# Sub-layer norm of the attention heads: mean square by split F32R matmuls, inverse root by Sqrt and a Vector reciprocal

A Trainium2 kernel in raw Bass, reviewed for correctness before it was run.

## The reference

~~~python
import math
import jax, jax.numpy as jnp
from jax import lax
import numpy as np
D_MODEL = 1024
BATCH = 1
SEQ = 512
DEPTH = 2
CHUNK = 64
N_MIXERS = 4
Q_BLOCK = 128
EPS = 1e-6
SUBLN_EPS = 1e-5
NEG = -1e30
N_BUCKETS = 32
MAX_DISTANCE = 128
N_ATT_HEADS = 8
DA_HEADS = N_ATT_HEADS
DA_DIM = D_MODEL // (2 * DA_HEADS)
DA_VDIM = 2 * DA_DIM
CONV_WIDTH = 31
SA_HEADS = N_ATT_HEADS
SA_DIM = D_MODEL // SA_HEADS
SA_LATENT = 256
IDX_HEADS = 8
IDX_DIM = 64
TOPK_MAX = 256
SA_QBLOCK = 64
SA_IN = D_MODEL + SA_LATENT + IDX_HEADS * IDX_DIM + IDX_DIM + IDX_HEADS
SG_CHUNK = 128
SG_WIDTH = 2 * D_MODEL
SG_GROUPS = 8
FFN_DIM = 2816
FFN_CONV = 3
kernel_name = "hybrid_streaming_interleaved_trunk"
def _n_of_kind(m):
    return len(range(m, DEPTH, N_MIXERS))
def rmsnorm(x, g, eps=EPS):
    x32 = x.astype(jnp.float32)
    y = x32 * lax.rsqrt(jnp.mean(x32 * x32, axis=-1, keepdims=True) + eps) * g.astype(jnp.float32)
    return y.astype(x.dtype)
def layernorm(x, g, b, eps=EPS):
    x32 = x.astype(jnp.float32)
    mu = jnp.mean(x32, axis=-1, keepdims=True)
    var = jnp.mean(jnp.square(x32 - mu), axis=-1, keepdims=True)
    y = (x32 - mu) * lax.rsqrt(var + eps) * g.astype(jnp.float32) + b.astype(jnp.float32)
    return y.astype(x.dtype)
def causal_dwconv(x, w):
    k = w.shape[0]
    return lax.conv_general_dilated(
        x, w[:, None, :].astype(x.dtype), window_strides=(1,), padding=[(k - 1, 0)],
        dimension_numbers=('NWC', 'WIO', 'NWC'), feature_group_count=x.shape[-1])
def rel_bucket(rel):
    nb = N_BUCKETS // 2
    max_exact = nb // 2
    ret = jnp.where(rel > 0, nb, 0)
    n = jnp.abs(rel)
    nf = jnp.maximum(n, 1).astype(jnp.float32)
    large = max_exact + (jnp.log(nf / max_exact) / math.log(MAX_DISTANCE / max_exact)
                         * (nb - max_exact)).astype(jnp.int32)
    large = jnp.minimum(large, nb - 1)
    return ret + jnp.where(n < max_exact, n, large)
def diff_attention(h, w_in, lam, subln_g, w_out, rel_table, lambda_init):
    B, S, _ = h.shape
    qkv = h @ w_in
    q, k, v = jnp.split(qkv, 3, axis=-1)
    q = q.reshape(B, S, DA_HEADS, 2, DA_DIM)
    k = k.reshape(B, S, DA_HEADS, 2, DA_DIM)
    v = v.reshape(B, S, DA_HEADS, DA_VDIM)
    lam32 = lam.astype(jnp.float32)
    lam_full = (jnp.exp(jnp.sum(lam32[0] * lam32[1])) - jnp.exp(jnp.sum(lam32[2] * lam32[3]))
                + lambda_init)
    nb = S // Q_BLOCK
    qb = q.reshape(B, nb, Q_BLOCK, DA_HEADS, 2, DA_DIM).swapaxes(0, 1)
    k_pos = jnp.arange(S)
    table = rel_table.astype(jnp.float32)
    scale = DA_DIM ** -0.5
    def block(args):
        qi, bi = args
        q_pos = bi * Q_BLOCK + jnp.arange(Q_BLOCK)
        logits = jnp.einsum('bqhmd,bkhmd->bhmqk', qi, k,
                            preferred_element_type=jnp.float32) * scale
        bias = table[rel_bucket(k_pos[None, :] - q_pos[:, None])].transpose(2, 0, 1)
        mask = (k_pos[None, :] // CHUNK) <= (q_pos[:, None] // CHUNK)
        logits = jnp.where(mask, logits + bias[:, None], NEG)
        p = jax.nn.softmax(logits, axis=-1)
        p = (p[:, :, 0] - lam_full * p[:, :, 1]).astype(v.dtype)
        return jnp.einsum('bhqk,bkhd->bqhd', p, v)
    o = lax.map(block, (qb, jnp.arange(nb)))
    o = o.swapaxes(0, 1).reshape(B, S, DA_HEADS, DA_VDIM)
    o = rmsnorm(o, subln_g, SUBLN_EPS) * (1.0 - lambda_init)
    return o.reshape(B, S, D_MODEL) @ w_out
def conformer_conv(h, w_pw1, b_pw1, w_dw, b_dw, ln_g, ln_b, w_pw2, b_pw2):
    a = h @ w_pw1 + b_pw1
    a = a[..., :D_MODEL] * jax.nn.sigmoid(a[..., D_MODEL:])
    a = causal_dwconv(a, w_dw) + b_dw
    a = jax.nn.silu(layernorm(a, ln_g, ln_b))
    return a @ w_pw2 + b_pw2
def sparse_attention(h, w_in, kv_g, w_uk, w_uv, w_out, rel_table):
    B, S, _ = h.shape
    proj = h @ w_in
    o1 = D_MODEL
    o2 = o1 + SA_LATENT
    o3 = o2 + IDX_HEADS * IDX_DIM
    o4 = o3 + IDX_DIM
    q = proj[..., :o1].reshape(B, S, SA_HEADS, SA_DIM)
    ckv = rmsnorm(proj[..., o1:o2], kv_g)
    iq = proj[..., o2:o3].reshape(B, S, IDX_HEADS, IDX_DIM) * (IDX_DIM ** -0.5)
    ik = proj[..., o3:o4]
    iw = proj[..., o4:] * (IDX_HEADS ** -0.5)
    q_lat = jnp.einsum('bshd,chd->bshc', q, w_uk) * (SA_DIM ** -0.5)
    topk = min(TOPK_MAX, S // 4)
    nb = S // SA_QBLOCK
    ql_b = q_lat.reshape(B, nb, SA_QBLOCK, SA_HEADS, SA_LATENT).swapaxes(0, 1)
    iq_b = iq.reshape(B, nb, SA_QBLOCK, IDX_HEADS, IDX_DIM).swapaxes(0, 1)
    iw_b = iw.reshape(B, nb, SA_QBLOCK, IDX_HEADS).swapaxes(0, 1)
    k_pos = jnp.arange(S)
    table = rel_table.astype(jnp.float32)
    def block(args):
        ql, iqb, iwb, bi = args
        q_pos = bi * SA_QBLOCK + jnp.arange(SA_QBLOCK)
        vis = (k_pos[None, :] // CHUNK) <= (q_pos[:, None] // CHUNK)
        rel = jax.nn.relu(jnp.einsum('bqhd,bkd->bqhk', iqb, ik,
                                     preferred_element_type=jnp.float32))
        score = jnp.einsum('bqhk,bqh->bqk', rel, iwb.astype(jnp.float32))
        score = jnp.where(vis[None], score, -jnp.inf)
        _, idx = lax.top_k(score, topk)
        c_sel = jax.vmap(lambda cb, ib: cb[ib])(ckv, idx)
        logits = jnp.einsum('bqhc,bqkc->bhqk', ql, c_sel, preferred_element_type=jnp.float32)
        bias = table[rel_bucket(idx - q_pos[None, :, None])].transpose(0, 3, 1, 2)
        valid = (idx // CHUNK) <= (q_pos[None, :, None] // CHUNK)
        logits = jnp.where(valid[:, None], logits + bias, NEG)
        p = jax.nn.softmax(logits, axis=-1).astype(c_sel.dtype)
        return jnp.einsum('bhqk,bqkc->bqhc', p, c_sel)
    o_lat = lax.map(block, (ql_b, iq_b, iw_b, jnp.arange(nb)))
    o_lat = o_lat.swapaxes(0, 1).reshape(B, S, SA_HEADS, SA_LATENT)
    o = jnp.einsum('bshc,chd->bshd', o_lat, w_uv).reshape(B, S, D_MODEL)
    return o @ w_out
def spatial_gating(h, w_in, b_in, ln_g, ln_b, w_s, b_s, w_out, b_out):
    B, S, _ = h.shape
    a = jax.nn.gelu(h @ w_in + b_in)
    u, v = jnp.split(a, 2, axis=-1)
    v = layernorm(v, ln_g, ln_b)
    n = S // SG_CHUNK
    v = v.reshape(B, n, SG_CHUNK, SG_GROUPS, SG_WIDTH // SG_GROUPS)
    tril = jnp.tril(jnp.ones((SG_CHUNK, SG_CHUNK), dtype=w_s.dtype))
    sv = jnp.einsum('gts,bnsgc->bntgc', w_s * tril, v) + b_s.T[None, None, :, :, None]
    return (u * sv.reshape(B, S, SG_WIDTH)) @ w_out + b_out
def conv_ffn(h, w_up, w_dw, b_dw, w_down):
    a = causal_dwconv(h @ w_up, w_dw) + b_dw
    g, val = jnp.split(a, 2, axis=-1)
    return (jax.nn.silu(g) * val) @ w_down
def setup_inputs(seed: int = 0) -> dict:
    key = jax.random.key(seed)
    ks = iter(jax.random.split(key, 64))
    D = D_MODEL
    nA, nB, nC, nD = _n_of_kind(0), _n_of_kind(1), _n_of_kind(2), _n_of_kind(3)
    def nrm(shape, scale):
        return jax.random.normal(next(ks), shape, jnp.float32) * scale
    def gain(shape):
        return 1.0 + nrm(shape, 0.02)
    return {
        "x": nrm((BATCH, SEQ, D), 1.0),
        "c": nrm((BATCH, D), 1.0),
        "rel_table": nrm((N_BUCKETS, N_ATT_HEADS), 0.5),
        "ada_w": nrm((DEPTH, D, 6 * D), 0.5 * D ** -0.5),
        "ada_b": nrm((DEPTH, 6 * D), 0.02),
        "norm_g": gain((DEPTH, 2, D)),
        "final_g": gain((D,)),
        "da_w_in": nrm((nA, D, 3 * D), D ** -0.5),
        "da_lam": nrm((nA, 4, DA_DIM), 0.1),
        "da_subln_g": gain((nA, DA_VDIM)),
        "da_w_out": nrm((nA, D, D), D ** -0.5),
        "cv_w_pw1": nrm((nB, D, 2 * D), D ** -0.5),
        "cv_b_pw1": nrm((nB, 2 * D), 0.02),
        "cv_w_dw": nrm((nB, CONV_WIDTH, D), CONV_WIDTH ** -0.5),
        "cv_b_dw": nrm((nB, D), 0.02),
        "cv_ln_g": gain((nB, D)),
        "cv_ln_b": nrm((nB, D), 0.02),
        "cv_w_pw2": nrm((nB, D, D), D ** -0.5),
        "cv_b_pw2": nrm((nB, D), 0.02),
        "sa_w_in": nrm((nC, D, SA_IN), D ** -0.5),
        "sa_kv_g": gain((nC, SA_LATENT)),
        "sa_w_uk": nrm((nC, SA_LATENT, SA_HEADS, SA_DIM), SA_LATENT ** -0.5),
        "sa_w_uv": nrm((nC, SA_LATENT, SA_HEADS, SA_DIM), SA_LATENT ** -0.5),
        "sa_w_out": nrm((nC, D, D), D ** -0.5),
        "sg_w_in": nrm((nD, D, 2 * SG_WIDTH), D ** -0.5),
        "sg_b_in": nrm((nD, 2 * SG_WIDTH), 0.02),
        "sg_ln_g": gain((nD, SG_WIDTH)),
        "sg_ln_b": nrm((nD, SG_WIDTH), 0.02),
        "sg_w_s": nrm((nD, SG_GROUPS, SG_CHUNK, SG_CHUNK), SG_CHUNK ** -0.5),
        "sg_b_s": gain((nD, SG_GROUPS, SG_CHUNK)),
        "sg_w_out": nrm((nD, SG_WIDTH, D), SG_WIDTH ** -0.5),
        "sg_b_out": nrm((nD, D), 0.02),
        "ff_w_up": nrm((DEPTH, D, 2 * FFN_DIM), D ** -0.5),
        "ff_w_dw": nrm((DEPTH, FFN_CONV, 2 * FFN_DIM), FFN_CONV ** -0.5),
        "ff_b_dw": nrm((DEPTH, 2 * FFN_DIM), 0.02),
        "ff_w_down": nrm((DEPTH, FFN_DIM, D), FFN_DIM ** -0.5),
    }
def reference(x, c, rel_table, ada_w, ada_b, norm_g, final_g,
              da_w_in, da_lam, da_subln_g, da_w_out,
              cv_w_pw1, cv_b_pw1, cv_w_dw, cv_b_dw, cv_ln_g, cv_ln_b, cv_w_pw2, cv_b_pw2,
              sa_w_in, sa_kv_g, sa_w_uk, sa_w_uv, sa_w_out,
              sg_w_in, sg_b_in, sg_ln_g, sg_ln_b, sg_w_s, sg_b_s, sg_w_out, sg_b_out,
              ff_w_up, ff_w_dw, ff_b_dw, ff_w_down):
    c_act = jax.nn.silu(c)
    for layer in range(DEPTH):
        kind = layer % N_MIXERS
        j = layer // N_MIXERS
        mod = c_act @ ada_w[layer] + ada_b[layer]
        sh1, sc1, g1, sh2, sc2, g2 = jnp.split(mod, 6, axis=-1)
        h = rmsnorm(x, norm_g[layer, 0]) * (1.0 + sc1[:, None]) + sh1[:, None]
        if kind == 0:
            lambda_init = 0.8 - 0.6 * math.exp(-0.3 * layer)
            y = diff_attention(h, da_w_in[j], da_lam[j], da_subln_g[j], da_w_out[j],
                               rel_table, lambda_init)
        elif kind == 1:
            y = conformer_conv(h, cv_w_pw1[j], cv_b_pw1[j], cv_w_dw[j], cv_b_dw[j],
                               cv_ln_g[j], cv_ln_b[j], cv_w_pw2[j], cv_b_pw2[j])
        elif kind == 2:
            y = sparse_attention(h, sa_w_in[j], sa_kv_g[j], sa_w_uk[j], sa_w_uv[j],
                                 sa_w_out[j], rel_table)
        else:
            y = spatial_gating(h, sg_w_in[j], sg_b_in[j], sg_ln_g[j], sg_ln_b[j],
                               sg_w_s[j], sg_b_s[j], sg_w_out[j], sg_b_out[j])
        x = x + g1[:, None] * y
        h = rmsnorm(x, norm_g[layer, 1]) * (1.0 + sc2[:, None]) + sh2[:, None]
        x = x + g2[:, None] * conv_ffn(h, ff_w_up[layer], ff_w_dw[layer], ff_b_dw[layer],
                                       ff_w_down[layer])
    return rmsnorm(x, final_g)
_drawn_inputs = setup_inputs
def setup_inputs(seed=0):
    import zlib
    import numpy as np
    out = dict(_drawn_inputs(seed))
    spreads = {}
    factors = {'norm_g': 5.105,
     'final_g': 7.322,
     'da_lam': 2.879,
     'da_subln_g': 8.0,
     'cv_b_pw1': 36.584,
     'cv_b_dw': 28.242,
     'cv_ln_g': 64.0,
     'cv_ln_b': 64.0,
     'cv_b_pw2': 51.321,
     'ff_b_dw': 7.171}
    for name, (base, spread) in spreads.items():
        noise = np.random.default_rng([zlib.crc32(name.encode()), seed]).standard_normal(out[name].shape)
        drawn = base * np.exp(spread * noise) if base else spread * noise
        out[name] = __import__('jax').numpy.asarray(drawn.astype(out[name].dtype))
    for name, factor in factors.items():
        out[name] = (out[name] * factor).astype(out[name].dtype)
    return out
~~~

## The kernel before

This version passed the check below.

Parts that the change does not touch are left out, as marked.

~~~python
from contextlib import ExitStack
from math import exp
import numpy as np
import concourse.bass as bass
from concourse import mybir
F32 = mybir.dt.float32
F32R = mybir.dt.float32r
ALU = mybir.AluOpType
ACT = mybir.ActivationFunctionType
P = 128
D = 1024
S = 512
DK = D // P
HEADS = 8
HD = D // (2 * HEADS)
QT = S // P
CHUNK = 64
FF = 2816
FM = FF // P
TAPS = 31
N_BUCKETS = 32
EPS = 1e-6
SUBLN_EPS = 1e-5
LAMBDA_INIT = 0.8 - 0.6 * exp(0.0)
NEG = -1e30
HUGE = 3e38
KEYS_BACK = S - 1
RELS = KEYS_BACK + P
RELS_PAD = 640
DOWN_K = (8, 7, 7)
TRI = (0, 1, 3, 6, 10)
COPIES = 16
PARAMS = {}
PARAM_COLS = 0
# ... lines 35 to 47 left out
HEAD = Phase(0, 0, 3, HEADS)
OUT = HEAD.after(2, DK // 2)
# ... lines 50 to 58 left out
SQ_ORDER = (4, 5, 0, 1, 2, 3, 6, 7)
EARLY = 4
FIRST_AT = (0, DK, DK // 2, DK + DK // 2)
MID = 5
LATE = 7
MID_CH, LATE_CH = 12, 12 + MID
SHIFT = (0, 24, 48, 72)
GATE = (16, 40, 64, 88)
HI_AT = (0, 2 * DK, 3 * DK, 5 * DK)
POOL_TAPS, PE_TAPS = 7, 4
MORE_PE_TAPS = {6: 2, 7: 5}
def pe_taps_of(t):
    return PE_TAPS + MORE_PE_TAPS.get(t, 0)
PRODS = POOL_TAPS
SHIFT_TILES = 3
class Count:
    def __init__(self):
        self.start, self.step, self.i, self.n = 0, 0, 0, 0
    def body(self, i):
        self.i, self.n = i, 0
    def loop(self, step):
        self.start, self.n, self.step = self.start + self.n, 0, step
    def tick(self):
        self.n += 1
        return 1
    def now(self, back=0):
        v = self.start + self.n - back
        return v + self.i * self.step if self.step else v
# ... lines 87 to 90 left out
def trunk(nc, w_tiles, ada_w, params, x_in, consts, table, lam, scratch, out):
    with ExitStack() as ctx:
        cursor = [(nc.sbuf_base + 63) // 64 * 64]
        def at(name, shape, dtype, offset):
            return nc.alloc_sbuf_tensor_at(name, shape, dtype, offset=offset)
        offset_of = {}
# ... lines 97 to 100 left out
            return t
        def sem(name):
            return ctx.enter_context(nc.semaphore(name))
        x = sb("x", [P, DK, S])
        prm = sb("prm", [P, PARAM_COLS])
        mod = sb("mod", [P, 96])
        gain = sb("gain", [P, 4, DK])
        small = sb("small", [P, 64])
        cact = sb("cact", [P, DK])
        gated_bias = sb("gated_bias", [P, DK])
        ident = sb("ident", [P, P])
        ones = sb("ones", [P, P])
        big = cursor[0]
        a_hi = sb("a_hi", [P, FM, S], F32R)
        a_lo = sb("a_lo", [P, FM, S], F32R)
        end = cursor[0]
        w_raw = sb("w_raw", [P, 2, DK, P])
        w_hi = sb("w_hi", [P, 6, DK, P], F32R)
        w_lo = sb("w_lo", [P, 6, DK, P], F32R)
        h_base = cursor[0]
        h_hi = sb("h_hi", [P, DK, S], F32R)
        h_lo = sb("h_lo", [P, DK, S], F32R)
        pad_g = sb("pad_g", [P, S + 2])
        pad_v = sb("pad_v", [P, S + 2])
        tmp0 = sb("tmp0", [P, S])
# ... lines 126 to 138 left out
        v_hi = sb("v_hi", [P, QT, P], F32R)
        v_lo = sb("v_lo", [P, QT, P], F32R)
        bias = sb("bias", [P, HEADS, S])
        z = sb("z", [P, 2 * P * TRI[QT]])
        pt_hi = sb("pt_hi", [P, QT, S], F32R)
        pt_lo = sb("pt_lo", [P, QT, S], F32R)
        ada_buf = sb("ada_buf", [P, 2, 2, S])
        o_base = cursor[0]
        o_t = sb("o_t", [P, HEADS, S])
        assert cursor[0] <= end
        acc = at("acc", [P, S], F32, offset_of["pad_g"])
        o_sq = at("o_sq", [P, S], F32, offset_of["pad_v"])
        tables = at("tables", [P, RELS_PAD + P], F32, o_base)
        onehot, mask = tables[0:N_BUCKETS, 0:RELS_PAD], tables[:, RELS_PAD:RELS_PAD + P]
        o_at = o_base + 4 * (RELS_PAD + P)
        v_even = at("v_even", [P, S], F32, offset_of["v_hi"])
        v_odd = at("v_odd", [P, S], F32, offset_of["v_lo"])
        tab = at("tab", [N_BUCKETS, P], F32, o_at)
        rel_rows = at("rel_rows", [P, RELS_PAD], F32, o_at + 4 * P)
        lam_t = at("lam_t", [P, 4, HD], F32, o_at + 4 * P + 4 * RELS_PAD)
        lam_p = at("lam_p", [P, 2, HD], F32, o_at + 4 * P + 4 * RELS_PAD + 16 * HD)
        first_sums = (acc[:], v_t[:], v_even[:], v_odd[:])
        piece_bytes = 4 * 2 * S
        homes_of_pieces = [offset_of["ada_buf"] + piece_bytes * n for n in range(2)]
        homes_of_pieces += [offset_of[t] + piece_bytes * (2 + n) for t in ("h_hi", "h_lo") for n in range(2)]
# ... lines 164 to 182 left out
        psum = ctx.enter_context(nc.psum_tensor("psum", [P, 8, S], F32))
        SC, PT, OB = 3, 5, 7
        FIRST_TURNS, FIRST_SQ, FIRST_SUM, FIRST_OUT, TABLE_AT = (4, 5), 4, 5, 3, 6
        WARM = 3
        def turn(n, m):
            return psum[:, 4 + m % 3] if n else psum[:, FIRST_TURNS[m % 2]]
        ACC_B, ACC_A, TAPS_PE, SHIFT_AT = 4, 5, 6, 7
        SUM_AT, SQ_AT = 0, 1
        DELTA_AT, RSTD_AT, SILU_AT = 4, 5, 6
        params_in, consts_in = sem("params_in"), sem("consts_in")
        x_landed = [sem(f"x_landed{n}") for n in range(4)]
        raw_landed = [sem("raw_landed0"), sem("raw_landed1")]
        ada_first_landed = [sem(f"ada_first_landed{n}") for n in range(16)]
        lam_in, first_sum = sem("lam_in"), sem("first_sum")
        ada_landed = [sem(f"ada_landed{n}") for n in range(2)]
        ada_mid_landed = [sem(f"ada_mid_landed{n}") for n in range(2)]
        ada_late_landed = [sem(f"ada_late_landed{n}") for n in range(4)]
        rel_out, rel_back, store = sem("rel_out"), sem("rel_back"), sem("store")
        ones_ready = sem("ones_ready")
        pool_mean = sem("pool_mean")
        mask_done = sem("mask_done")
        lo_done = sem("lo_done")
        bias_ready = sem("bias_ready")
        pool_conv = sem("pool_conv")
        hi_done = sem("hi_done")
        act_setup = sem("act_setup")
        sq_ready = sem("sq_ready")
        log_ready = sem("log_ready")
        rms_ready = sem("rms_ready")
        h_hi_ready = sem("h_hi_ready")
        qk_hi, v_copied, v_hi_done = sem("qk_hi"), sem("v_copied"), sem("v_hi_done")
        exps = sem("exps")
        pt_hi_done = sem("pt_hi_done")
        o_copied, o_squared, ms_read, o_inv = sem("o_copied"), sem("o_squared"), sem("ms_read"), sem("o_inv")
        pad_ready, silu_done, a_hi_done = sem("pad_ready"), sem("silu_done"), sem("a_hi_done")
        acc_started, merged = sem("acc_started"), sem("merged")
        sig_ready, prod_ready = sem("sig_ready"), sem("prod_ready")
        diag_ready = sem("diag_ready")
        delta_copied = sem("delta_copied")
        devsq_ready, ln_rstd, ln_silu = sem("devsq_ready"), sem("ln_rstd"), sem("ln_silu")
        used = sem("used")
        ada_mm = sem("ada_mm")
        q_done, k_done, sc_done, pt_done = sem("q_done"), sem("k_done"), sem("sc_done"), sem("pt_done")
        o_done, ms_done, ysum_mm, dsq_mm = sem("o_done"), sem("ms_done"), sem("ysum_mm"), sem("dsq_mm")
        dve_step = sem("dve_step")
        dve_setup = sem("dve_setup")
# ... lines 229 to 243 left out
                return prm[:, PARAMS[name] + n:PARAMS[name] + n + 1]
            return prm[:, bass.ds(n + PARAMS[name], 1)]
        def mcol(n):
            return mod[:, n:n + 1] if isinstance(n, int) else mod[:, bass.ds(n, 1)]
        def tile_of(t, n):
            return t[:, n, :] if isinstance(n, int) else t[:, bass.ds(n, 1), :].rearrange("p o s -> p (o s)")
        def f(t):
            return t.bitcast(F32)
        def lin(i, base, step):
            return base + step * i if isinstance(i, int) else i * step + base
        def piece(t, n):
            return t[n] if isinstance(n, int) else t[bass.ds(n, 1)].rearrange("o p n -> p (o n)")
        EPS5, NEG_LAM, SUB_G, EPS6, LSUM, LEXP, TABLE = 0, 1, 2, 3, 4, 6, 50
        GATE_COL = 40
        NM, SM, RS = 8, 16, 24
        def sm(n, k=1):
            return small[:, n:n + k]
        def slot_of(ph, i, l):
            pg = ph.per_group
            if ph is OUT and isinstance(i, int) and i == 1 and l < 2:
                return 2 + 3 * l
            return 3 * (l // pg) + l % pg
        def z_of(i, mp):
            w = P * (i + 1)
            at_ = 2 * P * TRI[i] + mp * w
# ... lines 269 to 271 left out
        FIRST_COL = S // 2
# ... lines 273 to 281 left out
        PE_PARTS = ((1, 3, 5), (1, 5), (), (0, 1, 2, 3))
# ... lines 283 to 383 left out
        def _(pool):
            nc.gpsimd.memset(ones[:], 1.0).then_inc(ones_ready, 1)
            def lo_tile(ph, i, l):
                pg = ph.per_group
                pool.wait_ge(hi_done, lin(i, ph.tile + l + 1, 2 * pg))
                slot, k = slot_of(ph, i, l), ph.chunks(l % pg)
                nc.gpsimd.tensor_tensor(w_lo[:, slot, 0:k], w_raw[:, (ph.tile + l) % 2, 0:k],
                                        f(w_hi[:, slot, 0:k]), ALU.subtract).then_inc(lo_done, 1)
            def conv_part(i, c):
                pool.wait_ge(prod_ready, lin(i, POOL_TAPS * c + 2, 2 * POOL_TAPS))
# ... lines 394 to 402 left out
            def bias_copy(g, par):
                nc.gpsimd.tensor_copy(tmps[par][:], tile_of(bias, g)).then_inc(bias_ready, 1)
            def mask_add(h):
                nc.gpsimd.tensor_tensor(bias[:, h, S - P:S], bias[:, h, S - P:S], mask, ALU.add)\
# ... lines 407 to 446 left out
            for m in range(DK // 2, DK):
                nc.gpsimd.tensor_tensor(y[:, m], y[:, m], delta[:], ALU.subtract).then_inc(pool_mean, 1)
            for l in range(4):
                lo_tile(PW2, 1, l)
# ... lines 451 to 455 left out
        def _(act):
            act.dma_start(tab[:].rearrange("b (n h) -> b n h", h=HEADS),
                          bass.AP(table.tensor, 0, [[HEADS, N_BUCKETS], [0, COPIES], [1, HEADS]])).then_inc(consts_in, 16)
            act.wait_ge(params_in, 16)
            nc.scalar.activation(cact[:], prm[:, PARAMS["c"]:PARAMS["c"] + DK], ACT.Silu).then_inc(act_setup, 1)
            def split_tile(ph, i, l):
                pg = ph.per_group
                t = ph.tile + l
                act.wait_ge(raw_landed[t % 2], lin(i, 16 * (t // 2 + 1), 16 * pg))
                slot, k = slot_of(ph, i, l), ph.chunks(l % pg)
                nc.scalar.activation(w_hi[:, slot, 0:k], w_raw[:, t % 2, 0:k], ACT.Copy).then_inc(hi_done, 1)
            def slots_free(ph, i, c):
                act.wait_ge(used, lin(i, ph.group + c - 1, 2))
            def split_group(ph, i, c):
                slots_free(ph, i, c)
                for j in range(ph.per_group):
                    split_tile(ph, i, ph.per_group * c + j)
            def load_table(function):
                nc.scalar.activation(sm(TABLE), ones[:, 0:1], function)
            def inverse_rms(n):
                act.wait_ge(sq_added, DK * (n + 1))
                nc.scalar.activation(rms[:], psum[:, OB], ACT.Ln, bias=sm(EPS6), scale=1.0 / D).then_inc(log_ready, 1)
                act.wait_ge(log_ready, n + 1 if n < 3 else n + 2)
                nc.scalar.activation(psum[:, OB], rms[:], ACT.Exp, scale=-0.5).then_inc(rms_ready, 1)
            for m in range(DK):
                act.wait_ge(x_landed[m // 2], 16)
                if m >= 3:
                    act.wait_ge(sq_added, m - 1)
                nc.scalar.activation(tmps[m % 2][:] if m else psum[:, FIRST_SQ], x[:, m], ACT.Square)\
                  .then_inc(sq_ready, 1)
            act.wait_ge(ones_ready, 1)
            load_table(ACT.Ln)
            split_tile(HEAD, 0, 0)
            act.wait_ge(first_sum, 1)
            act.wait_ge(dve_step, 2)
            nc.scalar.activation(rms[:], psum[:, OB], ACT.Ln, bias=sm(EPS6), scale=1.0 / D).then_inc(log_ready, 1)
            act.wait_ge(log_ready, 1)
            nc.scalar.activation(psum[:, OB], rms[:], ACT.Exp, scale=-0.5).then_inc(rms_ready, 1)
            split_tile(HEAD, 0, 1)
            def hi_of_h(n, m):
                act.wait_ge(t_ready, 8 * n + m + 1)
                nc.scalar.activation(h_hi[:, m], turn(n, m), ACT.Identity,
                                     bias=mod[:, SHIFT[n] + m:SHIFT[n] + m + 1]).then_inc(h_hi_ready, 1)
            def rel_rows_out():
                act.wait_ge(pt_done, 1)
                nc.scalar.activation(rel_rows[:, 0:S], psum[:, TABLE_AT], ACT.Copy).then_inc(pt_read, 1)
                act.wait_ge(pt_done, 2)
                nc.scalar.activation(rel_rows[:, S:RELS_PAD], psum[:, 2, 0:RELS_PAD - S], ACT.Copy)\
# ... lines 504 to 506 left out
            hi_of_h(0, 0)
            split_tile(HEAD, 0, 2)
            hi_of_h(0, 1)
            rel_rows_out()
            for m in range(2, DK // 2):
                hi_of_h(0, m)
            for l in range(3, 5):
                split_tile(HEAD, 0, l)
            act.wait_ge(dve_setup, 1)
            nc.scalar.activation(sm(LEXP, 2), sm(LSUM, 2), ACT.Exp).then_inc(ms_read, 1)
            for m in range(DK // 2, DK):
                hi_of_h(0, m)
            def norm_act(n, then=None):
                inverse_rms(n)
                if n == 4:
                    return
                for m in range(DK):
                    hi_of_h(n, m)
                    if m == 2:
                        slots_free(then, 0, 1)
                    if m in (2, 4):
                        split_tile(then, 0, then.per_group + (m - 2) // 2)
            def qk_hi_of(it, c, par):
                act.wait_ge(q_done, lin(it, c + 1, 2))
                nc.scalar.activation(q_hi[:, par], psum[:, 0], ACT.Copy, scale=HD ** -0.5).then_inc(qk_hi, 1)
                act.wait_ge(k_done, lin(it, c + 1, 2))
                nc.scalar.activation(k_hi[:, par], psum[:, 1], ACT.Copy).then_inc(qk_hi, 1)
            qk_hi_of(0, 0, 0)
            split_tile(HEAD, 0, 5)
            def copy_v(it, c):
                act.wait_ge(used, lin(it, c + 1, 2))
                nc.scalar.activation(v_t[:], psum[:, 2], ACT.Copy).then_inc(v_copied, 1)
            def o_high(m):
                act.wait_ge(o_normed, m + 2)
                nc.scalar.activation(h_hi[:, m], o_t[:, m], ACT.Copy).then_inc(h_hi_ready, 1)
            def attend_act(it, c, splits, next_qk, highs=False):
                def exp_of(i, mp):
# ... lines 544 to 547 left out
                    nc.scalar.activation(to, z_of(i, mp), ACT.Exp, bias=sm(NM + 2 * i + mp), scale=-1.0,
                                         accum_out=sm(SM + 2 * i + mp)).then_inc(exps, 1)
                def pt_hi_of(i):
                    act.wait_ge(pt_done, lin(it, PT0 + 5 * c + 2 + i, 10))
                    nc.scalar.activation(pt_hi[:, 0:i + 1, P * i:P * (i + 1)],
                                         psum[:, PT + (i + 1) % 2, 0:P * (i + 1)].rearrange("p (j q) -> p j q", q=P),
                                         ACT.Copy).then_inc(pt_hi_done, 1)
                def high(m):
                    if highs and m + EARLY < HEADS - 1:
# ... lines 557 to 562 left out
                nc.scalar.activation(v_hi[:].rearrange("p j d -> p (j d)"), psum[:, PT],
                                     ACT.Copy).then_inc(v_hi_done, 1)
                high(1)
                if splits:
# ... lines 567 to 582 left out
                if splits:
                    split_tile(*splits.pop(0))
                pt_hi_of(2)
                if next_qk:
                    qk_hi_of(*next_qk)
                pt_hi_of(3)
                if highs:
                    for l in range(2):
                        split_tile(OUT, 1, l)
                act.wait_ge(o_done, lin(it, c + 1, 2))
                nc.scalar.activation(tile_of(o_t, lin(it, c, 2)), psum[:, OB], ACT.Copy).then_inc(o_copied, 1)
                act.wait_ge(o_normed, lin(it, c + 1, 2))
                nc.scalar.activation(o_sq[:], psum[:, OB], ACT.Square).then_inc(o_squared, 1)
                if next_qk:
                    copy_v(it, c + 1)
                for m in range(EARLY if isinstance(it, int) and c == 0 else 0):
                    o_high(m)
                load_table(ACT.Ln)
                act.wait_ge(ms_done, lin(it, c + 1, 2))
                nc.scalar.activation(o_sq[:], psum[:, OB], ACT.Ln, bias=sm(EPS5),
                                     scale=1.0 / (2 * HD)).then_inc(ms_read, 1)
                act.wait_ge(ms_read, lin(it, c + 2, 2))
                nc.scalar.activation(o_sq[:], o_sq[:], ACT.Exp, scale=-0.5).then_inc(o_inv, 1)
            copy_v(0, 0)
            with act.Fori(0, 3) as it:
                attend_act(it, 0, [(HEAD_FROM_2, it, j) for j in range(3)], (it, 1, 1))
                attend_act(it, 1, [(HEAD_FROM_2, it, 3 + j) for j in range(3)], (it + 1, 0, 0))
            attend_act(3, 0, [(OUT, 0, 0), (OUT, 0, 1)], (3, 1, 1))
            attend_act(3, 1, [(OUT, 0, 2), (OUT, 0, 3)], None, highs=True)
            o_high(HEADS - 1)
            def squares(i, c, base, per_group):
                for j in range(per_group):
                    n = per_group * c + j
                    act.wait_ge(x_done, lin(i, base + n + 1, 2 * per_group))
                    act.wait_ge(sq_added, lin(i, base + DK + n - 1, 2 * per_group))
                    nc.scalar.activation(tmps[n % 2][:], tile_of(x, lin(i, n, 2 * per_group)),
                                         ACT.Square).then_inc(sq_ready, 1)
            def residual_phase(ph, then, base, per_group):
                if ph.bodies == 2:
# ... lines 622 to 636 left out
            def up_phase(ph, then, layer):
                def group(i, c, nxt):
# ... lines 639 to 643 left out
                    nc.scalar.activation(taps_g[c], psum[:, 2 * c], ACT.Identity, bias=w[3],
                                         scale=w[2]).then_inc(pad_ready, 1)
                    nc.scalar.activation(taps_v[c], psum[:, 2 * c + 1], ACT.Identity, bias=w[7],
                                         scale=w[6]).then_inc(pad_ready, 1)
                    slots_free(nxt[0], nxt[1], nxt[2])
                    split_tile(nxt[0], nxt[1], nxt[0].per_group * nxt[2])
# ... lines 650 to 652 left out
                    act.wait_ge(gated, lin(i, FM * layer + c + 1, 2))
                    nc.scalar.activation(tile_of(a_hi, m), psum[:, 2 * c], ACT.Copy).then_inc(a_hi_done, 1)
                    for j in range(2, nxt[0].per_group):
                        split_tile(nxt[0], nxt[1], nxt[0].per_group * nxt[2] + j)
# ... lines 657 to 670 left out
            def conv_group(i, c, nxt, beside=()):
# ... lines 672 to 674 left out
                nc.scalar.activation(sig[:], psum[:, 2 * c + 1], ACT.Sigmoid,
                                     bias=col("b_pw1", lin(i, DK + c, 2))).then_inc(sig_ready, 1)
                t, last = 2 * i + c, 2 * i + c == DK - 1
                if not last:
# ... lines 679 to 687 left out
                for n, bank in enumerate((ACC_A, ACC_B) if t < DK // 2 else (ACC_A,)):
                    tap = TAPS - 1 - n
                    nc.scalar.activation(psum[:, bank], u_pad[:, c, tap:tap + S], ACT.Copy,
                                         scale=col("w_dw", TAPS * t + tap)).then_inc(acc_started, 1)
                for n in range(POOL_TAPS):
                    b = POOL_TAPS * c + n
# ... lines 694 to 696 left out
                    if n == 0:
                        nc.scalar.activation(prod[:, b % PRODS], u_pad[:, c, n:n + S], ACT.Identity,
                                             bias=col("b_dw", lin(i, c, 2)), scale=tap).then_inc(prod_ready, 1)
                    else:
                        nc.scalar.activation(prod[:, b % PRODS], u_pad[:, c, n:n + S], ACT.Copy,
# ... lines 702 to 745 left out
        def _(pe):
# ... lines 747 to 790 left out
            def stay_warm(n, bank=TABLE_AT):
                with pe.Fori(0, n):
                    nc.tensor.matmul(psum[:, bank, 0:P], ones[:], ones[:], start=True, stop=True)
            pe.wait_ge(ones_ready, 1)
            stay_warm(14)
            pe.wait_ge(act_setup, 1)
            first_parts(0)
            pe.wait_ge(sq_added, DK)
            nc.tensor.matmul(psum[:, OB], ones[:], rms[:], start=True, stop=True).then_inc(first_sum, 1)
            stay_warm(6)
            first_product(0)
# ... lines 802 to 807 left out
            nc.tensor.matmul(psum[:, 2, 0:RELS_PAD - S], tab[:], onehot[:, S:RELS_PAD],
                             start=True, stop=True).then_inc(pt_done, 1)
            stay_warm(2, FIRST_OUT)
            def first_qk(k):
# ... lines 812 to 852 left out
                    if k == DK - 1:
                        k_last.then_inc(k_done, 1)
                    for step in steps.get(k, ()):
                        step()
                weights_ready(ph, i2, cc, 3)
                pe.wait_ge(v_copied, h)
                for k in range(DK):
                    v_last = mm3(psum[:, 2], 3 * cc + 2, k, h_hi[:, k], h_lo[:, k], k == 0, k == DK - 1)
                    if k == DK - 1:
                        v_last.then_inc(used, 1)
                    for step in steps.get(DK + k, ()):
                        step()
            def attention_steps(it, c):
                def scores(i):
                    w = P * (i + 1)
                    if i == 0:
                        pe.wait_ge(qk_lo, lin(it, 2 * c + 2, 4))
                    for mp in range(2):
                        pe.wait_ge(sc_read, lin(it, SC0 + 8 * c + 2 * i + mp - 1, 16))
                        rows = slice(HD * mp, HD * (mp + 1))
                        q = [t[rows, c, P * i:P * (i + 1)] for t in (q_hi, q_lo)]
                        k = [t[rows, c, 0:w] for t in (k_hi, k_lo)]
                        dst = psum[:, SC + mp, 0:w]
                        nc.tensor.matmul(dst, q[0], k[0], start=True, stop=False)
                        nc.tensor.matmul(dst, q[0], k[1], start=False, stop=False)
                        nc.tensor.matmul(dst, q[1], k[0], start=False, stop=True).then_inc(sc_done, 1)
                def entry_free(e):
                    pe.wait_ge(pt_read, lin(it, PT0 + 6 * c + e - 1, 12))
# ... lines 881 to 893 left out
                def output():
                    pe.wait_ge(pt_read, lin(it, PT0 + 6 * c + 5, 12))
                    pe.wait_ge(ms_read, lin(it, c + 1, 2))
                    for j in range(QT):
                        dst = psum[:, OB, P * j:S]
                        nc.tensor.matmul(dst, v_hi[:, j], pt_hi[:, j, P * j:S], start=(j == 0), stop=False)
                        nc.tensor.matmul(dst, v_hi[:, j], pt_lo[:, j, P * j:S], start=False, stop=False)
                        last = nc.tensor.matmul(dst, v_lo[:, j], pt_hi[:, j, P * j:S], start=False, stop=(j == QT - 1))
                    last.then_inc(o_done, 1)
                def ada():
                    pe.wait_ge(ada_used, lin(it, 8 * (CH0 + c + 1), 16))
                    entry_free(5)
                    ada_product(PT + 1, acc[:])
                def mean_square():
                    pe.wait_ge(o_squared, lin(it, c + 1, 2))
                    nc.tensor.matmul(psum[:, OB], ones[:], o_sq[:], start=True, stop=True).then_inc(ms_done, 1)
                return {0: (lambda: scores(0),), 1: (turn_v, lambda: scores(1)), 2: (lambda: scores(2),),
                        3: (lambda: scores(3), lambda: turn_p(0)), 5: (lambda: turn_p(1),), 7: (lambda: turn_p(2),),
                        10: (lambda: turn_p(3),), 12: (output,), 14: (ada,), 15: (mean_square,)}
            with pe.Fori(0, 3) as it:
                head_products(it, 0, attention_steps(it, 0), base=1)
                head_products(it, 1, attention_steps(it, 1), base=1)
            head_products(3, 0, attention_steps(3, 0), base=1)
            def out_chunk(c, k):
                if k == 0:
                    weights_ready(OUT, 0, c, 2)
                pe.wait_ge(h_ready, DK + k + 1)
                for j in range(2):
# ... lines 922 to 1065 left out
        def _(dve):
            own = Count()
            V = nc.vector
# ... lines 1069 to 1167 left out
            norm_tiles(0, DK // 2, DK)
            dve.wait_ge(ms_read, 1)
            V.tensor_tensor(sm(NEG_LAM), sm(LEXP + 1), sm(LEXP), ALU.subtract).then_inc(dve_step, own.tick())
            dve.wait_ge(dve_step, own.now())
            V.tensor_scalar(sm(NEG_LAM), sm(NEG_LAM), -LAMBDA_INIT, None, ALU.add).then_inc(dve_step, own.tick())
            def norm(n):
                if n < 4:
# ... lines 1175 to 1179 left out
                for m in range(DK):
                    V.scalar_tensor_tensor(out=x[:, m], in0=x[:, m], scalar=col("final_g", m),
                                           in1=psum[:, OB], op0=ALU.mult, op1=ALU.mult).then_inc(t_ready, 1)
            def qk_lo_of(it, c, par):
                dve.wait_ge(qk_hi, lin(it, 2 * c + 1, 4))
                V.scalar_tensor_tensor(out=q_lo[:, par], in0=psum[:, 0], scalar=HD ** -0.5, in1=f(q_hi[:, par]),
                                       op0=ALU.mult, op1=ALU.subtract).then_inc(qk_lo, 1)
                dve.wait_ge(qk_hi, lin(it, 2 * c + 2, 4))
                V.tensor_tensor(k_lo[:, par], psum[:, 1], f(k_hi[:, par]), ALU.subtract).then_inc(qk_lo, 1)
            qk_lo_of(0, 0, 0)
            def logits(it, c, i):
                if i == 0:
                    dve.wait_ge(bias_ready, lin(it, c + 1, 2))
                dve.wait_ge(sc_done, lin(it, 8 * c + 2 * i + 2, 16))
                V.memset(sm(GATE_COL + QT * (c % 2) + i), 0.0).then_inc(dve_step, own.tick())
                for mp in range(2):
                    w = P * (i + 1)
                    V.tensor_tensor_reduce(z_of(i, mp), psum[:, SC + mp, 0:w],
                                           tmps[c % 2][:, S - w:S], -1.0, HUGE, ALU.add, ALU.min,
                                           sm(NM + 2 * i + mp)).then_inc(sc_read, 1)
            def o_low(m):
                dve.wait_ge(h_hi_ready, DK + m + 1)
                V.tensor_tensor(h_lo[:, m], o_t[:, m], f(h_hi[:, m]), ALU.subtract).then_inc(h_ready, 1)
            def attend(it, c, next_qk, lows=False):
                def mix(i):
                    dve.wait_ge(exps, lin(it, 8 * c + 2 * i + 2, 16))
                    V.reciprocal(sm(RS + 2 * i, 2), sm(SM + 2 * i, 2)).then_inc(dve_step, own.tick())
                    dve.wait_ge(dve_step, own.now())
                    e1 = psum[:, OB, 0:P * (i + 1)]
                    V.tensor_scalar(e1, e1, sm(RS + 2 * i + 1), sm(NEG_LAM), ALU.mult, ALU.mult)\
                     .then_inc(dve_step, own.tick())
                    dve.wait_ge(dve_step, own.now())
                    V.scalar_tensor_tensor(out=z_of(i, 0), in0=z_of(i, 0), scalar=sm(RS + 2 * i), in1=e1,
                                           op0=ALU.mult, op1=ALU.add).then_inc(p_ready, 1)
                def pt_lo_of(i):
                    dve.wait_ge(pt_hi_done, lin(it, 4 * c + i + 1, 8))
                    cols = slice(P * i, P * (i + 1))
                    V.tensor_tensor(pt_lo[:, 0:i + 1, cols],
                                    psum[:, PT + (i + 1) % 2, 0:P * (i + 1)].rearrange("p (j q) -> p j q", q=P),
                                    f(pt_hi[:, 0:i + 1, cols]), ALU.subtract).then_inc(pt_read, 1)
                def ada(n):
                    dve.wait_ge(ada_landed[n % 2], lin(it, 16 * (2 * c + n // 2 + 1), 64))
                    for kk in range(2):
# ... lines 1223 to 1231 left out
                V.tensor_tensor(v_lo[:].rearrange("p j d -> p (j d)"), psum[:, PT],
                                f(v_hi[:].rearrange("p j d -> p (j d)")), ALU.subtract).then_inc(pt_read, 1)
                mix(0)
                logits(it, c, 2)
# ... lines 1236 to 1241 left out
                mix(2)
                pt_lo_of(1)
                low(4)
                low(5)
                ada(1)
                mix(3)
                pt_lo_of(2)
                low(6)
                if next_qk:
                    qk_lo_of(*next_qk)
                pt_lo_of(3)
                ada(2)
                def rest_of_ada():
                    ada(3)
                    dve.wait_ge(ada_mm, lin(it, CH0 + c + 1, 2))
                    ch4 = lin(it, 4 * (CH0 + c), 8)
                    to = mod[:, ch4:ch4 + 4] if isinstance(it, int) else mod[:, bass.ds(ch4, 4)]
                    b4 = lin(it, PARAMS["ada_b"] + 4 * (CH0 + c), 8)
                    ab = prm[:, b4:b4 + 4] if isinstance(it, int) else prm[:, bass.ds(b4, 4)]
                    V.tensor_tensor(to, psum[:, PT + 1, 0:4], ab, ALU.add).then_inc(pt_read, 1)
                if not lows:
                    rest_of_ada()
                if next_qk:
                    logits(it, c + 1, 0)
                for m in range(EARLY if isinstance(it, int) and c == 0 else 0):
                    o_low(m)
                dve.wait_ge(o_copied, lin(it, c + 1, 2))
                dve.wait_ge(o_inv, lin(it, c + 1, 2))
                o_g = tile_of(o_t, lin(it, c, 2))
                V.scalar_tensor_tensor(out=o_g, in0=o_g, scalar=sm(SUB_G), in1=o_sq[:],
                                       op0=ALU.mult, op1=ALU.mult).then_inc(o_normed, 1)
                if lows:
                    o_low(HEADS - 1)
                    rest_of_ada()
            logits(0, 0, 0)
            own.loop(24)
            with dve.Fori(0, 3) as it:
                own.body(it)
                attend(it, 0, (it, 1, 1))
                attend(it, 1, (it + 1, 0, 0))
            own.end_loop(3)
            attend(3, 0, (3, 1, 1))
            attend(3, 1, None, lows=True)
            def clear_sum(n):
                dve.wait_ge(t_ready, DK * n)
                V.memset(rms[:], 0.0).then_inc(dve_step, own.tick())
                dve.wait_ge(dve_step, own.now())
            def add_group(i, c, base, per_group):
                for j in range(per_group):
                    n = per_group * c + j
                    dve.wait_ge(sq_added, lin(i, base + DK + n, 2 * per_group))
                    add_squares(lin(i, base + DK + n + 1, 2 * per_group), n % 2)
            def residual(i, c, ph, base, per_group, gate, last=False):
                dve.wait_ge(used, lin(i, ph.group + c + 1, 2))
                for j in range(per_group):
# ... lines 1297 to 1322 left out
            def up(layer):
                def group(i, c):
# ... lines 1325 to 1327 left out
                    V.scalar_tensor_tensor(out=g[:, 1:S], in0=psum[:, 2 * c, 0:S - 1], scalar=w[1], in1=g[:, 1:S],
                                           op0=ALU.mult, op1=ALU.add).then_inc(dve_step, own.tick())
                    dve.wait_ge(pad_ready, lin(i, 2 * (FM * layer + c) + 2, 4))
                    V.scalar_tensor_tensor(out=v[:, 1:S], in0=psum[:, 2 * c + 1, 0:S - 1], scalar=w[5],
                                           in1=v[:, 1:S], op0=ALU.mult, op1=ALU.add).then_inc(dve_step, own.tick())
                    dve.wait_ge(dve_step, own.now(back=1))
                    V.scalar_tensor_tensor(out=g[:, 2:S], in0=psum[:, 2 * c, 0:S - 2], scalar=w[0], in1=g[:, 2:S],
                                           op0=ALU.mult, op1=ALU.add).then_inc(conv_g, 1)
                    dve.wait_ge(dve_step, own.now())
                    V.scalar_tensor_tensor(out=v[:, 2:S], in0=psum[:, 2 * c + 1, 0:S - 2], scalar=w[4],
                                           in1=v[:, 2:S], op0=ALU.mult, op1=ALU.add).then_inc(taps_done, 1)
# ... lines 1339 to 1502 left out
def kernel(**inputs):
# ... lines 1504 to 1542 left out
    args = [nc.dram_tensor(n, v.shape, mybir.dt.from_np(v.dtype), kind="ExternalInput").ap() for n, v in arrays.items()]
    scratch = nc.dram_tensor("rel_scratch", (P, RELS_PAD), F32, kind="Internal").ap()
    out = nc.dram_tensor("out", (P, DK, S), F32, kind="ExternalOutput").ap()
# ... lines 1546 to 1549 left out
~~~

## The change

The per-head mean square was one fp32 matmul of `ones` against `o_sq`. It becomes two F32R matmuls of a rounded `ones_r` against a high part and a low part of the squares: the Scalar engine squares in place in PSUM and rounds the high part, and the Vector engine subtracts to get the low part. The inverse root moves from Ln and Exp to Sqrt on the Scalar engine and a reciprocal on the Vector engine. The Exp table is reloaded ahead of the next head's softmax, and the Vector engine's ada work is split so that the low part is ready early.

~~~diff
--- before.py
+++ after.py
@@ -109,8 +109,9 @@
         cact = sb("cact", [P, DK])
         gated_bias = sb("gated_bias", [P, DK])
         ident = sb("ident", [P, P])
         ones = sb("ones", [P, P])
+        ones_r = sb("ones_r", [P, P], F32R)
         big = cursor[0]
         a_hi = sb("a_hi", [P, FM, S], F32R)
         a_lo = sb("a_lo", [P, FM, S], F32R)
         end = cursor[0]
@@ -147,8 +148,10 @@
         o_t = sb("o_t", [P, HEADS, S])
         assert cursor[0] <= end
         acc = at("acc", [P, S], F32, offset_of["pad_g"])
         o_sq = at("o_sq", [P, S], F32, offset_of["pad_v"])
+        sq_hi = at("sq_hi", [P, S], F32R, offset_of["pad_v"])
+        sq_lo = at("sq_lo", [P, S], F32R, offset_of["rms"])
         tables = at("tables", [P, RELS_PAD + P], F32, o_base)
         onehot, mask = tables[0:N_BUCKETS, 0:RELS_PAD], tables[:, RELS_PAD:RELS_PAD + P]
         o_at = o_base + 4 * (RELS_PAD + P)
         v_even = at("v_even", [P, S], F32, offset_of["v_hi"])
@@ -197,9 +200,9 @@
         ada_landed = [sem(f"ada_landed{n}") for n in range(2)]
         ada_mid_landed = [sem(f"ada_mid_landed{n}") for n in range(2)]
         ada_late_landed = [sem(f"ada_late_landed{n}") for n in range(4)]
         rel_out, rel_back, store = sem("rel_out"), sem("rel_back"), sem("store")
-        ones_ready = sem("ones_ready")
+        ones_ready, ones_rounded = sem("ones_ready"), sem("ones_rounded")
         pool_mean = sem("pool_mean")
         mask_done = sem("mask_done")
         lo_done = sem("lo_done")
         bias_ready = sem("bias_ready")
@@ -212,9 +215,10 @@
         h_hi_ready = sem("h_hi_ready")
         qk_hi, v_copied, v_hi_done = sem("qk_hi"), sem("v_copied"), sem("v_hi_done")
         exps = sem("exps")
         pt_hi_done = sem("pt_hi_done")
-        o_copied, o_squared, ms_read, o_inv = sem("o_copied"), sem("o_squared"), sem("ms_read"), sem("o_inv")
+        sq_hi_done, sq_lo_done = sem("sq_hi_done"), sem("sq_lo_done")
+        o_copied, o_squared, ms_read = sem("o_copied"), sem("o_squared"), sem("ms_read")
         pad_ready, silu_done, a_hi_done = sem("pad_ready"), sem("silu_done"), sem("a_hi_done")
         acc_started, merged = sem("acc_started"), sem("merged")
         sig_ready, prod_ready = sem("sig_ready"), sem("prod_ready")
         diag_ready = sem("diag_ready")
@@ -252,9 +256,9 @@
         def lin(i, base, step):
             return base + step * i if isinstance(i, int) else i * step + base
         def piece(t, n):
             return t[n] if isinstance(n, int) else t[bass.ds(n, 1)].rearrange("o p n -> p (o n)")
-        EPS5, NEG_LAM, SUB_G, EPS6, LSUM, LEXP, TABLE = 0, 1, 2, 3, 4, 6, 50
+        EPS5, NEG_LAM, SUB_G, EPS6, LSUM, LEXP, TABLE, TABLE_SQRT = 0, 1, 2, 3, 4, 6, 50, 51
         GATE_COL = 40
         NM, SM, RS = 8, 16, 24
         def sm(n, k=1):
             return small[:, n:n + k]
@@ -470,9 +474,9 @@
                 slots_free(ph, i, c)
                 for j in range(ph.per_group):
                     split_tile(ph, i, ph.per_group * c + j)
             def load_table(function):
-                nc.scalar.activation(sm(TABLE), ones[:, 0:1], function)
+                nc.scalar.activation(sm(TABLE_SQRT if function == ACT.Sqrt else TABLE), ones[:, 0:1], function)
             def inverse_rms(n):
                 act.wait_ge(sq_added, DK * (n + 1))
                 nc.scalar.activation(rms[:], psum[:, OB], ACT.Ln, bias=sm(EPS6), scale=1.0 / D).then_inc(log_ready, 1)
                 act.wait_ge(log_ready, n + 1 if n < 3 else n + 2)
@@ -515,8 +519,10 @@
             act.wait_ge(dve_setup, 1)
             nc.scalar.activation(sm(LEXP, 2), sm(LSUM, 2), ACT.Exp).then_inc(ms_read, 1)
             for m in range(DK // 2, DK):
                 hi_of_h(0, m)
+            act.wait_ge(ones_ready, 1)
+            nc.scalar.activation(ones_r[:], ones[:], ACT.Copy).then_inc(ones_rounded, 1)
             def norm_act(n, then=None):
                 inverse_rms(n)
                 if n == 4:
                     return
@@ -591,19 +597,22 @@
                         split_tile(OUT, 1, l)
                 act.wait_ge(o_done, lin(it, c + 1, 2))
                 nc.scalar.activation(tile_of(o_t, lin(it, c, 2)), psum[:, OB], ACT.Copy).then_inc(o_copied, 1)
                 act.wait_ge(o_normed, lin(it, c + 1, 2))
-                nc.scalar.activation(o_sq[:], psum[:, OB], ACT.Square).then_inc(o_squared, 1)
+                nc.scalar.activation(psum[:, OB], psum[:, OB], ACT.Square).then_inc(o_squared, 1)
+                act.wait_ge(o_squared, lin(it, c + 1, 2))
+                nc.scalar.activation(sq_hi[:], psum[:, OB], ACT.Copy).then_inc(sq_hi_done, 1)
                 if next_qk:
                     copy_v(it, c + 1)
                 for m in range(EARLY if isinstance(it, int) and c == 0 else 0):
                     o_high(m)
-                load_table(ACT.Ln)
+                load_table(ACT.Sqrt)
                 act.wait_ge(ms_done, lin(it, c + 1, 2))
-                nc.scalar.activation(o_sq[:], psum[:, OB], ACT.Ln, bias=sm(EPS5),
+                nc.scalar.activation(o_sq[:], psum[:, OB], ACT.Sqrt, bias=sm(EPS5),
                                      scale=1.0 / (2 * HD)).then_inc(ms_read, 1)
                 act.wait_ge(ms_read, lin(it, c + 2, 2))
-                nc.scalar.activation(o_sq[:], o_sq[:], ACT.Exp, scale=-0.5).then_inc(o_inv, 1)
+                if next_qk:
+                    load_table(ACT.Exp)
             copy_v(0, 0)
             with act.Fori(0, 3) as it:
                 attend_act(it, 0, [(HEAD_FROM_2, it, j) for j in range(3)], (it, 1, 1))
                 attend_act(it, 1, [(HEAD_FROM_2, it, 3 + j) for j in range(3)], (it + 1, 0, 0))
@@ -861,8 +870,9 @@
                     if k == DK - 1:
                         v_last.then_inc(used, 1)
                     for step in steps.get(DK + k, ()):
                         step()
+            pe.wait_ge(ones_rounded, 1)
             def attention_steps(it, c):
                 def scores(i):
                     w = P * (i + 1)
                     if i == 0:
@@ -904,10 +914,11 @@
                     pe.wait_ge(ada_used, lin(it, 8 * (CH0 + c + 1), 16))
                     entry_free(5)
                     ada_product(PT + 1, acc[:])
                 def mean_square():
-                    pe.wait_ge(o_squared, lin(it, c + 1, 2))
-                    nc.tensor.matmul(psum[:, OB], ones[:], o_sq[:], start=True, stop=True).then_inc(ms_done, 1)
+                    pe.wait_ge(sq_lo_done, lin(it, c + 1, 2))
+                    nc.tensor.matmul(psum[:, OB], ones_r[:], sq_hi[:], start=True, stop=False)
+                    nc.tensor.matmul(psum[:, OB], ones_r[:], sq_lo[:], start=False, stop=True).then_inc(ms_done, 1)
                 return {0: (lambda: scores(0),), 1: (turn_v, lambda: scores(1)), 2: (lambda: scores(2),),
                         3: (lambda: scores(3), lambda: turn_p(0)), 5: (lambda: turn_p(1),), 7: (lambda: turn_p(2),),
                         10: (lambda: turn_p(3),), 12: (output,), 14: (ada,), 15: (mean_square,)}
             with pe.Fori(0, 3) as it:
@@ -1250,32 +1261,38 @@
                 if next_qk:
                     qk_lo_of(*next_qk)
                 pt_lo_of(3)
                 ada(2)
-                def rest_of_ada():
-                    ada(3)
+                def ada_out():
                     dve.wait_ge(ada_mm, lin(it, CH0 + c + 1, 2))
                     ch4 = lin(it, 4 * (CH0 + c), 8)
                     to = mod[:, ch4:ch4 + 4] if isinstance(it, int) else mod[:, bass.ds(ch4, 4)]
                     b4 = lin(it, PARAMS["ada_b"] + 4 * (CH0 + c), 8)
                     ab = prm[:, b4:b4 + 4] if isinstance(it, int) else prm[:, bass.ds(b4, 4)]
                     V.tensor_tensor(to, psum[:, PT + 1, 0:4], ab, ALU.add).then_inc(pt_read, 1)
                 if not lows:
-                    rest_of_ada()
+                    ada(3)
+                dve.wait_ge(sq_hi_done, lin(it, c + 1, 2))
+                V.tensor_tensor(sq_lo[:], psum[:, OB], f(sq_hi[:]), ALU.subtract).then_inc(sq_lo_done, 1)
+                if not lows:
+                    ada_out()
                 if next_qk:
                     logits(it, c + 1, 0)
                 for m in range(EARLY if isinstance(it, int) and c == 0 else 0):
                     o_low(m)
                 dve.wait_ge(o_copied, lin(it, c + 1, 2))
-                dve.wait_ge(o_inv, lin(it, c + 1, 2))
+                dve.wait_ge(ms_read, lin(it, c + 2, 2))
+                V.reciprocal(o_sq[:], o_sq[:]).then_inc(dve_step, own.tick())
+                dve.wait_ge(dve_step, own.now())
                 o_g = tile_of(o_t, lin(it, c, 2))
                 V.scalar_tensor_tensor(out=o_g, in0=o_g, scalar=sm(SUB_G), in1=o_sq[:],
                                        op0=ALU.mult, op1=ALU.mult).then_inc(o_normed, 1)
                 if lows:
                     o_low(HEADS - 1)
-                    rest_of_ada()
+                    ada(3)
+                    ada_out()
             logits(0, 0, 0)
-            own.loop(24)
+            own.loop(26)
             with dve.Fori(0, 3) as it:
                 own.body(it)
                 attend(it, 0, (it, 1, 1))
                 attend(it, 1, (it + 1, 0, 0))
~~~

## The check

The check is the build for the chip, then a run in the instruction-level simulator with its race detector on. The run must end, and the outputs must be finite and agree with the reference within bounds. The ways it can end:

A. it passes
B. a data race: two accesses to the same memory (SBUF, PSUM or DRAM) that nothing orders, a PSUM bank conflict among them
C. a semaphore race: a wait that different increments can meet, or an increment or clear that is not ordered with a wait and can change what the wait sees
D. deadlock or hang: instructions wait on each other for ever, whether the build finds the cycle, the simulator stops, or the run times out
E. NaN or inf turns up in an output or on the way
F. wrong values: finite, but they differ from the reference by more than the check allows
G. a read of memory that was never written or still holds another tile's data, or an access out of bounds
H. the build refuses the kernel: no space, an operand or instruction that the hardware rules do not allow, or a check of the builder such as low-precision accumulation
I. the chip stops the program with an error

## The review, before the run

Head h = 2*it + c throughout.

**PSUM bank OB.** The chain for one head is:
- PE `output` signals `o_done`.
- ACT copies OB to `o_t`, squares OB in place, waits on `o_squared` >= h+1, then copies OB to `sq_hi`.
- DVE waits on `sq_hi_done` >= h+1, reads OB and `sq_hi`, and writes `sq_lo`.
- PE waits on `sq_lo_done` >= h+1 and overwrites OB with `start=True`.
- ACT waits on `ms_done` and takes Sqrt.

Each hand-over between engines has a semaphore, and PE's wait covers ACT's reads through DVE. The Trainium skill's PSUM page forbids two engines in one bank and quadrant at once; no two engines overlap in bank 7 here. The one unwaited step is ACT's in-place Square after ACT's Copy of the same bank. That is a write after a read on one in-order engine. The read-after-write that follows is waited on.

**`sq_hi` over `o_sq` (pad_v).**
- ACT writes `sq_hi` after `o_normed` >= h+1, so head h-1's final multiply has read `o_sq`. The initial increment shows in `o_high`, which waits m+2.
- Sqrt writes `o_sq` after `ms_done`, which follows PE's and DVE's reads of `sq_hi`.
- The reciprocal waits on `ms_read` >= h+2. One setup increment plus one per head gives exactly h+2. The multiply then waits on `dve_step`.

**`sq_lo` over `rms`.**
- The first norm's reads of `rms` by PE and ACT end before attention starts.
- Between heads, DVE has waited for `ms_read`, which follows PE's read of `sq_lo`.
- After head 7, `clear_sum` is on DVE behind the same wait.

**`dve_step` counts.** Each head has 4 mixes of 2 ticks and 4 logits of 1, so 12. The reciprocal makes 13, and two heads make 26, matching `own.loop(26)`. The only visible wait by another engine is `act.wait_ge(dve_step, 2)` at the start, which the new ticks do not affect.

**Deadlock, ordinary heads.** PE runs `ada` at step 14 and `mean_square` at step 15. DVE does `ada(3)`, then `sq_lo`, then waits for `ada_mm`, so step 14 is never starved. ACT's `sq_hi` needs only step 12. `copy_v` needs `used`, which PE raises before step 15. The next head's `logits` needs scores after `mean_square`, whose `sq_lo` comes earlier on DVE.

**Deadlock, last head.** DVE makes `sq_lo`, normalises, then does `ada(3)` and `ada_out()`. The old order already forced PE's last `ada` behind `mean_square`.

**`ones_rounded`.** ACT raises it after `hi_of_h(0, 7)`. PE waits after the code for the first head's products, which needs those tiles anyway. Nothing visible that ACT needs before that point is issued by PE after the wait.

**Matmul flags and dtypes.** `start=True, stop=False` then `start=False, stop=True` is one group over the whole bank. Both operands are F32R, written as F32R by ACT Copy or DVE subtract, like the other split operands.

**Numerics.** 1.0 rounds exactly, and high plus low keeps nearly the whole fp32 square. 1/sqrt(ms/128 + eps) equals the old exp(-0.5 ln). The argument is positive because of the `EPS5` bias.

**Tables.** Sqrt uses column 51 of `small`, clear of every column index visible.

**Space.** `ones_r` adds 512 bytes per partition to the permanent area. The attention overlay sums to 90112 bytes, exactly `a_hi` plus `a_lo`, and does not grow. The visible permanent tensors plus an estimated 793 parameter columns reach about 212.5 thousand bytes. The Trainium skill's SBUF page gives about 208 KiB usable, 212992 bytes. It appears to fit, but narrowly.

**Least trusted.** The SBUF total, since some allocations are not shown, and then the in-place Square under the race detector.

A 80%, B 7%, C 2%, D 3%, E 1%, F 2%, G 1%, H 4%, I 0%

Forecast: A

## The result

The version passed the check. It also gave the right result on a Trainium2 chip.

## An earlier try

An earlier version of this change failed with a data race:

~~~text
RaceCondition: Single-core race (core 0)
WRITE(psum) without proper synchronization with prior op READ(psum) which is Activation instruction #59, but this WRITE is only synchronized with Activation instructions through #56.
Prior Instruction I-1434 : ACT Activation wait:S[ms_done]>=R[Activation_tmp_1416] out=[dt.float32@o_sq_85_set:[[512, 128], [1, 512]]] in=[dt.float32@psum_set+3584:[[4096, 128], [1, 512]], dt.float32@small_53_set:[[64, 128], [1, 1]], 0.0078125, 0] func=ActivationFunctionType.Sqrt  update:S[ms_read]++1
Current Instruction I-1443 : ACT Activation wait:S[sc_read]>=R[Activation_tmp_1440] out=[dt.float32@psum_set+3584:[[4096, 128], [1, 128]], dt.float32@small_53_set+17:[[64, 128], [1, 1]]] in=[dt.float32@z_79_set+128:[[2560, 128], [1, 128]], dt.float32@small_53_set+9:[[64, 128], [1, 1]], -1, 0] func=ActivationFunctionType.Exp  update:S[exps]++1
~~~

From that version to this one:

~~~diff
--- before.py
+++ after.py
@@ -603,18 +603,19 @@
                 nc.scalar.activation(sq_hi[:], psum[:, OB], ACT.Copy).then_inc(sq_hi_done, 1)
                 if next_qk:
                     copy_v(it, c + 1)
                 for m in range(EARLY if isinstance(it, int) and c == 0 else 0):
                     o_high(m)
                 load_table(ACT.Sqrt)
                 act.wait_ge(ms_done, lin(it, c + 1, 2))
                 nc.scalar.activation(o_sq[:], psum[:, OB], ACT.Sqrt, bias=sm(EPS5),
                                      scale=1.0 / (2 * HD)).then_inc(ms_read, 1)
+                act.wait_ge(ms_read, lin(it, c + 2, 2))
                 if next_qk:
                     load_table(ACT.Exp)
             copy_v(0, 0)
             with act.Fori(0, 3) as it:
                 attend_act(it, 0, [(HEAD_FROM_2, it, j) for j in range(3)], (it, 1, 1))
                 attend_act(it, 1, [(HEAD_FROM_2, it, 3 + j) for j in range(3)], (it + 1, 0, 0))
             attend_act(3, 0, [(OUT, 0, 0), (OUT, 0, 1)], (3, 1, 1))
             attend_act(3, 1, [(OUT, 0, 2), (OUT, 0, 3)], None, highs=True)
             o_high(HEADS - 1)
~~~

## Why

**The wait that decided it.** Two of the Scalar engine's uses of bank OB, in consecutive heads, decide it. Head h's Sqrt reads it: `nc.scalar.activation(o_sq[:], psum[:, OB], ACT.Sqrt, bias=sm(EPS5),`. The next head's second-map Exp for the first query tile then writes 128 columns of the same bank. The two accesses run on one engine, yet the earlier try failed on exactly this pair.

The two versions differ in one line: `act.wait_ge(ms_read, lin(it, c + 2, 2))`. `ms_read` gets one setup increment and one per head, so h+2 is reached only when head h's Sqrt has completed. Every later Scalar instruction then follows that read. Before the change the same wait stood in front of `ACT.Exp, scale=-0.5`, which read `o_sq`. When that Exp moved to the Vector engine as a reciprocal, the wait lost its visible reader but kept its second duty over OB.

**Why no other wait covered it.** The flagged Exp waits on `sc_read`. On the Vector engine the order is: `sq_lo`, then `logits(it, c + 1, 0)`, which raises `sc_read`, and only then `dve.wait_ge(ms_read, lin(it, c + 2, 2))`. So `sc_read` carries knowledge of `sq_hi_done` but not of the Sqrt. If the numbers count consecutive Scalar instructions, Sqrt is 59, the table load 58, `copy_v` 57 and the `sq_hi` Copy 56. That agrees with "only synchronized with Activation instructions through #56".

Both flagged instructions wait on register values, so both lie in the loop body. The Sqrt comes first in code, so it is in the `c = 0` half and the Exp in the `c = 1` half.

**The rest of OB.** `output` waits for the previous head's last read of OB through `pe.wait_ge(ms_read, lin(it, c + 1, 2))`, that is, head h-1's Sqrt. Within a head, `o_squared`, `sq_hi_done`, `sq_lo_done` and `ms_done` hand the bank on. Had `mean_square` kept waiting on `o_squared`, the matmul could have overwritten OB while the Vector engine was forming `sq_lo` (not run).

**Aliased buffers.** `sq_hi` shares bytes with `o_sq`; `act.wait_ge(o_normed, lin(it, c + 1, 2))` puts it after head h-1's final multiply. `sq_lo` shares bytes with `rms`. From the second head on, the Vector engine writes it after the previous head's `ms_read` wait, and that follows PE's read by way of `ms_done`.

**Counts.** Four mixes of two ticks, four logits of one and the reciprocal make 13 per head, so `own.loop(26)` is right. Left at 24, `assert self.n == self.step` in `end_loop` would have stopped the kernel before any run (not run).

**Numerics.** High and low parts recover the square to nearly fp32, and the sum is one accumulation group with a single `start=True`. The check and the chip run both agreed.

**Not settled.** In code, nothing visible makes the in-place Square wait for the Copy to `o_t` before it. Its `o_normed` wait covers only head h-1. This pair passed the detector, and the runs do not show why it differs from the Sqrt and Exp pair.

## On a chip

The chip run gave the right result, so Sqrt's accuracy and the F32R rounding held for the inputs it ran; the Trainium skill's ScalarE page says Sqrt's tables are built to a loose error budget, so other inputs would need measuring. One right run does not prove that the unwaited Copy and Square pair is safe under all timing; nothing shown settles that.

## The review in hindsight

The forecast was right, and the counts behind it hold: h+2 for `ms_read`, 26 for `own.loop`, the alias orders and the step order on PE.

It reached the answer without closing the riskiest place. The OB chain ends with "ACT waits on `ms_done` and takes Sqrt." and does not go on to the next head, where the Scalar engine's Exp writes that bank again. The kept line `act.wait_ge(ms_read, lin(it, c + 2, 2))` on the Scalar engine is what guards this. The review credits `ms_read` through the Vector engine's wait alone, for the reciprocal and for the reuse of `sq_lo`.

It also excused the Copy and Square with "a write after a read on one in-order engine". The earlier try shows that this reason does not hold in general: the detector refused such a pair on the Scalar engine. The review did list the in-place Square among its least trusted places, which was the right kind of doubt. The doubt ranked first there, the SBUF total, did not come true: the build accepted the kernel.

## What to carry to other kernels

When an instruction moves to another engine, list everything its wait was ordering before dropping the wait: it may guard the reuse of a bank as well as the value that was read. Follow each PSUM bank past the end of a trip to its first writer in the next one. Matmuls of one row tile on PE apart, do not count on program order on one engine: one write after a read on the Scalar engine was refused until the read's completion semaphore was waited on, and why the Copy and Square pair passed without such a wait is not known.
